# A change to a kernel

A Trainium2 kernel in Tile for eight cores. Each change is traced through the code before it is run; then its result is given, and at the end why.

## The inputs

From the reference program:

~~~python
D_MODEL = 1024
BATCH = 1
SEQ = 256
DEPTH = 2
N_MEM = 256
DN_HEADS = 4
DN_HEAD_DIM = 128
DN_WIDTH = DN_HEADS * DN_HEAD_DIM
DN_CONV = 4
DN_CHUNK = 64
DA_HEADS = 8
DA_HEAD_DIM = 64
DA_WIDTH = DA_HEADS * DA_HEAD_DIM
DA_BRANCHES = ((128, 1), (512, 4), (2048, 16))
DA_BLOCK = 128
MIX_WIDTH = DN_WIDTH + DA_WIDTH
AB_IN = 4 * DN_WIDTH + 2 * DN_HEADS + 3 * DA_WIDTH
SC_WIDTH = D_MODEL
SC_CONV = 3
XA_HEADS = 4
XA_HEAD_DIM = D_MODEL // XA_HEADS
N_EXPERTS = 16
N_GROUPS = 4
EXPERTS_PER_GROUP = N_EXPERTS // N_GROUPS
TOP_K = 2
D_EXPERT = D_MODEL // 2
DEEPNORM_ALPHA = (2 * DEPTH) ** 0.25
DEEPNORM_BETA = (8 * DEPTH) ** -0.25
LN_EPS = 1e-5
RMS_EPS = 1e-6
N_EVEN = (DEPTH + 1) // 2
N_ODD = DEPTH // 2
kernel_name = 'hybrid_deltanet_dilated_shortconv_moe'
_drawn_inputs = setup_float32
def setup_float32(seed: int = 0) -> dict:
    key = jax.random.key(0)
    ks = jax.random.split(key, 24)
    f32 = jnp.float32
    def nrm(k, shape, scale):
        return scale * jax.random.normal(k, shape, f32)
    d = D_MODEL
    dt = jnp.exp(jax.random.uniform(ks[5], (N_EVEN, DN_HEADS), f32, math.log(1e-3), math.log(1e-1)))
    return {
        'x': nrm(ks[0], (BATCH, SEQ, d), 1.0),
        'mem': nrm(ks[1], (BATCH, N_MEM, d), 1.0),
        'ab_w_in': nrm(ks[2], (N_EVEN, d, AB_IN), d ** -0.5),
        'ab_conv_w': nrm(ks[3], (N_EVEN, DN_CONV, 3 * DN_WIDTH), DN_CONV ** -0.5),
        'ab_a_log': jnp.log(jax.random.uniform(ks[4], (N_EVEN, DN_HEADS), f32, 1.0, 16.0)),
        'ab_dt_bias': dt + jnp.log(-jnp.expm1(-dt)),
        'ab_norm_w': 1.0 + nrm(ks[6], (N_EVEN, DN_HEAD_DIM), 0.02),
        'ab_w_out': nrm(ks[7], (N_EVEN, MIX_WIDTH, d), DEEPNORM_BETA * MIX_WIDTH ** -0.5),
        'sc_w_in': nrm(ks[8], (N_ODD, d, 3 * SC_WIDTH), d ** -0.5),
        'sc_conv_w': nrm(ks[9], (N_ODD, SC_CONV, SC_WIDTH), SC_CONV ** -0.5),
        'sc_w_out': nrm(ks[10], (N_ODD, SC_WIDTH, d), DEEPNORM_BETA * SC_WIDTH ** -0.5),
        'xa_w_q': nrm(ks[11], (DEPTH, d, d), d ** -0.5),
        'xa_w_kv': nrm(ks[12], (DEPTH, d, 2 * d), d ** -0.5),
        'xa_w_o': nrm(ks[13], (DEPTH, d, d), DEEPNORM_BETA * d ** -0.5),
        'router_w': nrm(ks[14], (d, N_EXPERTS), d ** -0.5),
        'router_b': nrm(ks[15], (N_EXPERTS,), 0.01),
        'moe_w_gate': nrm(ks[16], (DEPTH, N_EXPERTS, d, D_EXPERT), d ** -0.5),
        'moe_w_up': nrm(ks[17], (DEPTH, N_EXPERTS, d, D_EXPERT), d ** -0.5),
        'moe_w_down': nrm(ks[18], (DEPTH, N_EXPERTS, D_EXPERT, d), DEEPNORM_BETA * D_EXPERT ** -0.5),
        'ln_g': 1.0 + nrm(ks[19], (DEPTH, 3, d), 0.02),
        'ln_b': nrm(ks[20], (DEPTH, 3, d), 0.02),
    }
def setup_float32(seed=0):
    import zlib
    import numpy as np
    out = dict(_drawn_inputs(seed))
    spreads = {}
    factors = {'ab_norm_w': 2.936}
    for name, (base, spread) in spreads.items():
        noise = np.random.default_rng([zlib.crc32(name.encode()), seed]).standard_normal(out[name].shape)
        drawn = base * np.exp(spread * noise) if base else spread * noise
        out[name] = __import__('jax').numpy.asarray(drawn.astype(out[name].dtype))
    for name, factor in factors.items():
        out[name] = (out[name] * factor).astype(out[name].dtype)
    return out
def setup_inputs():
    return {k: jnp.asarray(v).astype(jnp.bfloat16) for k, v in setup_float32(0).items()}
~~~

## The kernel

This version passes the check below. Parts that the changes do not touch are left out, as marked.

~~~python
import numpy as np
import concourse.bass as bass
from concourse import mybir
AX = ("core_a", "core_b", "hbm")
BF = mybir.dt.bfloat16
F16 = mybir.dt.float16
F32 = mybir.dt.float32
ALU = mybir.AluOpType
ACT = mybir.ActivationFunctionType
XY = mybir.AxisListType.X
G8 = [list(range(8))]
ALPHA = float(4.0 ** 0.25)
def input_shard_spec():
    return {
        "ab_a_log": (None, ("core_a", "core_b")),
        "ab_dt_bias": (None, ("core_a", "core_b")),
        "ab_norm_w": (None, "hbm"),
        "sc_w_out": (None, AX, None),
        "xa_w_q": (None, "hbm", ("core_a", "core_b")),
        "xa_w_o": (None, ("core_a", "core_b"), "hbm"),
        "moe_w_gate": (None, AX, None, None),
        "moe_w_up": (None, AX, None, None),
        "moe_w_down": (None, AX, None, None),
    }
def dump(name, ap):
    pass
def _consts():
    i = np.arange(128)
    P, F = np.meshgrid(i, i, indexing="ij")
# ... lines 30 to 63 left out
    for c in range(4):
        bsel[c, c * 32:(c + 1) * 32] = 1.0
    return c32, c16, gsel, bsel
def kernel(tc, ins, outs):
    nc = tc.nc
# ... lines 69 to 76 left out
    V, S, PE, GP, SP = nc.vector, nc.scalar, nc.tensor, nc.gpsimd, nc.sync
    with tc.sbuf_pool(name="cst", bufs=1) as cp, tc.sbuf_pool(name="wk", bufs=1) as wk, \
# ... lines 79 to 82 left out
        def T(shape, dt, name, pool=None, tag=None, bufs=None):
            kw = {}
            if tag:
                kw["tag"] = tag
            if bufs:
                kw["bufs"] = bufs
            return (pool or cur[0]).tile(shape, dt, name=name, **kw)
        def psum(name, dt=F32, tag="ps"):
            n = 512 if dt == F32 else 1024
            return pp.tile([128, n], dt, name=name, tag=tag, bufs=3 if tag == "bg" else 4)
        cols = [0]
        def mm(o, l, r, st, sp, **k):
            cols[0] += int(np.prod(o.shape[1:]))
            return PE.matmul(o, lhsT=l, rhs=r, start=st, stop=sp, **k)
        NOSYNC = mybir.DependencyInfo(mybir.DependencyClass.NoSync, mybir.DependencyReason.DATA)
        SYNC = mybir.DependencyInfo(mybir.DependencyClass.Sync, mybir.DependencyReason.DATA)
        tabs = {"cur": None, "since": []}
        def table(name):
            pl = S.preload_act_table_set(name)
            for i in tabs["since"]:
                tc.add_manual_dep(pl.ins, i.name, NOSYNC, reason="table order")
            tabs["cur"], tabs["since"] = pl.ins, []
        def A(o, i, func, **k):
            r = S.activation(o, i, func, **k)
            tc.add_manual_dep(r.ins, tabs["cur"].name, NOSYNC, reason="table order")
            tabs["since"].append(r.ins)
            return r
        def cpy(o, i, k):
            (V.tensor_copy if k else S.copy)(o, i)
        blk = []
        anchor = [None, None]
        hooks = []
        def hook(n=1):
            for _ in range(n):
                if hooks:
                    next(hooks[0], None)
        wz = T([128, 384], BF, "wz", cp)
        GP.memset(wz[:], 0.0)
        wp = pp.tile([128, 256], F32, name="wp", tag="wp", bufs=1)
        def warm(n):
            for _ in range(n):
                mm(wp[:], wz[:, 0:128], wz[:, 128:384], True, True)
        def idle(n, h=1):
            c = cols[0]
            hook(h)
            warm(n - (cols[0] - c) // 256)
        w_gl = [None]
        def bulk(dst, src, after=None):
            d = SP.dma_start(out=dst, in_=src)
            if after is not None:
                tc.add_manual_dep(d.ins, after.ins.name, SYNC, reason="load window")
            blk.append(d.ins)
# ... lines 135 to 138 left out
        SP.dma_start(out=x_sb[:], in_=ins["x"][0].rearrange("(a p) d -> p a d", p=128))
        c16 = T([128, c16n.shape[1]], F16, "c16", cp)
        S.dma_start(out=c16[:], in_=c16d[:, :])
        cw = T([4, 3, 128], BF, "cw")
        cwd = ins["ab_conv_w"][0]
        S.dma_start(out=cw[:, 0:2, :], in_=cwd[:, 0:1024].rearrange("k (j c) -> k j c", j=2)[:, :, bass.ds(hda * 128, 128)])
        S.dma_start(out=cw[:, 2, 0:64], in_=cwd[:, bass.ds(pida * 64 + 1024, 64)])
        S.dma_start(out=cw[:, 2, 64:128], in_=cwd[:, bass.ds(hda * 128 + ((pida + 1) % 2) * 64 + 1024, 64)])
        win = T([128, 8, 642], BF, "win", tag="win", bufs=1)
        wv = ins["ab_w_in"][0].rearrange("(k p) c -> p k c", p=128)
        def ldw(dst, off, n):
            SP.dma_start(out=win[:, :, dst:dst + n], in_=wv[:, :, off])
# ... lines 151 to 157 left out
        GP.dma_start(out=sm[:, 0:1], in_=ins["ab_a_log"][0:1, 0:1].broadcast_to([128, 1]))
        GP.dma_start(out=sm[:, 1:2], in_=ins["ab_dt_bias"][0:1, 0:1].broadcast_to([128, 1]))
        nwb = T([64, 1], BF, "nwb")
        GP.dma_start(out=nwb[:], in_=ins["ab_norm_w"][0].rearrange("(p o) -> p o", o=1))
        c32 = T([128, c32n.shape[1]], F32, "c32", cp)
        SP.dma_start(out=c32[:, 0:640], in_=c32d[:, 0:640])
        mem = T([128, 2, 1024], BF, "mem", tag="xm", bufs=1)
# ... lines 165 to 171 left out
        def load_xa(l, after=None):
            kvd = ins["xa_w_kv"][l].rearrange("(k p) (j c) -> p k j c", p=128, j=2)
            for j in range(2):
                bulk(wkv[l][:, :, j, :], kvd[:, :, j, bass.ds(hd * 256, 256)], after)
            bulk(wq[l][:], ins["xa_w_q"][l].rearrange("(k p) c -> p k c", p=128), after)
            bulk(wo[l][:], ins["xa_w_o"][l].rearrange("(k p) c -> p k c", p=128), after)
# ... lines 178 to 183 left out
        for c in range(4):
            SP.dma_start(out=xo[c * 32:(c + 1) * 32, :], in_=ins["x"][0, bass.ds(pid * 32, 32), c * 256:(c + 1) * 256])
        gb_s = T([4, 2, 6, 256], BF, "gb_s", cp)
        GP.dma_start(out=gb_s[:, 0], in_=ins["ln_g"].rearrange("l i (c f) -> c (l i) f", c=4))
        GP.dma_start(out=gb_s[:, 1], in_=ins["ln_b"].rearrange("l i (c f) -> c (l i) f", c=4))
        bsel = T([4, 128], F16, "bsel", cp)
        GP.dma_start(out=bsel[:], in_=bseld[:, :])
        gsel = T([16, 2, 128], F16, "gsel", cp)
        SP.dma_start(out=gsel[:], in_=gseld[bass.ds(pid, 1)].rearrange("o e a m -> (o e) a m"))
        rw = T([128, 8, 16], BF, "rw", cp)
        GP.dma_start(out=rw[:], in_=ins["router_w"].rearrange("(k p) e -> p k e", p=128))
        rb16 = T([32, 16], BF, "rb16", cp)
        GP.dma_start(out=rb16[:], in_=ins["router_b"].rearrange("(o e) -> o e", o=1).broadcast_to([32, 16]))
        moe = {}
        def load_moe(l, which, pool, after=None):
            for nm, e in which:
                nk, nf = (4, 1024) if nm == "down" else (8, 512)
                t = T([128, nk, nf], BF, f"m{nm}{l}{e}", wk if (nm, e) in MW[:2] else pool, tag=f"m{nm}{e}", bufs=1)
                bulk(t[:], ins["moe_w_" + nm][l, e].rearrange("(k p) f -> p k f", p=128), after)
                moe[nm, l, e] = t
        MW = [("gate", 0), ("up", 0), ("gate", 1), ("up", 1), ("down", 0), ("down", 1)]
        load_xa(1)
        NW = 2
        load_moe(0, MW[:NW], wk)
        id32, S32, U32, L32, B16 = [c32[:, i * 128:(i + 1) * 128] for i in range(5)]
        lnc = c32[:, 640:1152]
        id16 = c16[:, 0:128]
        Sel = [c16[:, 640 + a * 32:672 + a * 32] for a in range(2)]
        idb = T([128, 128], BF, "idb", cp)
        V.tensor_copy(idb[:], id16)
        eps = T([128, 3], F32, "eps", cp)
        GP.memset(eps[:, 0:1], 1e-6)
        GP.memset(eps[:, 1:2], 1e-5)
        GP.memset(eps[:, 2:3], 1.0)
        onesb = T([128, 128], BF, "onesb", cp)
        GP.memset(onesb[:], 1.0)
        pad = T([128, 3, 260], F16, "pad")
        GP.memset(pad[:, :, 0:3], 0.0)
        chm32 = T([128, 2], F32, "chm32", cp)
        GP.tensor_copy(chm32[:], c16[:, 704:706])
        id2, ME, MT = [T([128, 2, 128], F16, f"msk{i}") for i in range(3)]
        for i, m in zip((0, 3, 4), (id2, ME, MT)):
            for a in range(2):
                GP.tensor_copy(m[:, a, :], c16[:, i * 128:(i + 1) * 128])
        cnt = [0]
        def exchange(dst, src, **pat):
            cnt[0] += 1
            with tc.collective(replica_groups=G8, shared_outs=[dst], sems=1, stream=f"x{cnt[0]}") as cc:
                (r,) = cc.sems
                n = cc.remote_dma_broadcast_einops(dst, src, remote_sem=r, **pat)
                cc.wait_inc(r, n, acquire=[dst])
        gbt = T([128, 6, 2, 256], BF, "gbt", cp)
        gsb = T([4, 128], BF, "gsb", cp)
        GP.tensor_copy(gsb[:], bsel[:])
        def ln_params(i):
            p = psum("gbp", tag="bg")
            mm(p[:, 0:512], gsb[:], gb_s[:, :, i, :], True, True)
            S.copy(gbt[:, i].rearrange("p a f -> p (a f)"), p[:])
        def out_proj(act_t, w):
            rvs = []
            for a in range(2):
                ys = T([128, 1024], F16, f"ysend{a}", wk, tag=f"ysend{a}", bufs=1)
                for h in range(2):
                    p = psum("yp")
                    mm(p[:], act_t[:, a].rearrange("p s t -> p (s t)"), w[:, h * 512:(h + 1) * 512], True, True)
                    cpy(ys[:, h * 512:(h + 1) * 512], p[:], h)
                rvs.append(send_half(a, ys))
            return rvs
        lnq = []
        def send_half(a, ys):
            rv = T([128, 1024], F16, f"yrecv{a}", wk, tag=f"yrecv{a}", bufs=1)
            exchange(rv[:], ys[:], rearrange="R (S p) f -> S (R p) f")
            return rv
        def reduce_to_owner(rvs, nw=13):
            p = psum("ysum")
            for _ in range(2):
                if lnq and nw:
                    ln_params(lnq.pop(0))
            warm(nw)
            for a in range(2):
                for c in range(4):
                    anchor[0] = mm(p[c * 32:(c + 1) * 32, 0:256], Sel[a], rvs[a][:, c * 256:(c + 1) * 256], a == 0, a == 1)
            return p
        def layer_norm(h, y, i, dt=F32):
            t = T([128, 256], F32, "lnt", tag="lnt", bufs=2)
            st = T([128, 2], F32, "lnst", tag="lnst", bufs=2)
            junk = T([128, 256], BF, "lnj", tag="lnj", bufs=1)
            V.scalar_tensor_tensor(out=t[:], in0=h[:], scalar=ALPHA, in1=y[:, 0:256], op0=ALU.mult, op1=ALU.add, accum_out=st[:, 0:1])
            A(junk[:], t[:], ACT.Square, accum_out=st[:, 1:2])
            p = psum("lnp")
            idle(4)
            mm(p[:, 0:2], S32, st[:], True, True)
            idle(9)
            mv = T([128, 4], F32, "lnmv", tag="lnmv", bufs=2)
            V.tensor_scalar(out=mv[:, 2:3], in0=p[:, 0:1], scalar1=p[:, 0:1], scalar2=p[:, 1:2], op0=ALU.mult, op1=ALU.subtract)
            A(mv[:, 3:4], mv[:, 2:3], ACT.Ln, bias=eps[:, 1:2], scale=-1.0)
            A(mv[:, 3:4], mv[:, 3:4], ACT.Exp, scale=-0.5)
            V.scalar_tensor_tensor(out=t[:], in0=t[:], scalar=p[:, 0:1], in1=gbt[:, i, 0, :], op0=ALU.subtract, op1=ALU.mult)
            hn = T([128, 256], dt, "h", tag="h" if dt == F32 else "ho", bufs=2)
            V.scalar_tensor_tensor(out=hn[:], in0=t[:], scalar=mv[:, 3:4], in1=gbt[:, i, 1, :], op0=ALU.mult, op1=ALU.add)
            dump(f"h{i}", hn[:])
            return hn
        def transpose_h(h, lo=False):
            p = psum("htp")
            for f in range(2):
                PE.transpose(p[:, f * 128:(f + 1) * 128], h[:, f * 128:(f + 1) * 128], id32)
            warm(2)
            hi = T([128, 2, 4, 32], F16, "hi", tag="hi", bufs=2)
            S.copy(hi[:].rearrange("p a c t -> p (a c t)"), p[:, 0:256])
            l = None
            if lo:
                l = T([128, 2, 4, 32], F16, "lo", tag="lo", bufs=2)
                V.tensor_tensor(out=l[:].rearrange("p a c t -> p (a c t)"), in0=p[:, 0:256], in1=hi[:].rearrange("p a c t -> p (a c t)"), op=ALU.subtract)
            return hi, l
        def gather_h(hi):
            ha = T([128, 8, 2, 4, 32], F16, "hall", tag="hall", bufs=1)
            exchange(ha[:].rearrange("p r a c t -> p r (a c t)"), hi[:].rearrange("p a c t -> p (a c t)"), repeat="R p f -> S p R f")
            return ha
        def hchunk(ha, k):
            return ha[:, :, k % 2, k // 2, :]
        memT = T([128, 8, 256], BF, "memT", wk)
        def mem_transpose():
            for j in range(2):
                p = psum("mtp", BF, tag="bg")
                pv = p[:].rearrange("p (k t) -> p k t", k=4)
                for k in range(4):
                    for a in range(2):
                        PE.transpose(pv[:, k, a * 128:(a + 1) * 128], mem[:, a, (j * 4 + k) * 128:(j * 4 + k + 1) * 128], idb[:])
                yield
                S.copy(memT[:, j * 4:j * 4 + 2, :], pv[:, 0:2])
                V.tensor_copy(memT[:, j * 4 + 2:j * 4 + 4, :], pv[:, 2:4])
        def xa_prep(l, res):
            kvT = T([128, 2, 2, 256], BF, "kvT", wk, tag="kvT", bufs=1)
            Am = T([128, 4, 256], BF, "Am", wk, tag="Am", bufs=2)
            Bm = T([128, 2, 512], BF, "Bm", wk, tag="Bm", bufs=2)
            res.extend([Am, Bm])
            def proj_kv(j):
                for c in range(2):
                    p = psum("kvp", tag="bg")
                    for k in range(8):
                        mm(p[:, 0:256], wkv[l][:, k, j, c * 128:(c + 1) * 128], memT[:, k, :], k == 0, k == 7)
                    yield
                    cpy(kvT[:, j, c, :], p[:, 0:256], c)
            p = psum("wqp", BF, tag="bg")
            for c in range(2):
                for d in range(4):
                    PE.transpose(p[:, c * 512 + d * 128:c * 512 + (d + 1) * 128], wq[l][:, d, c * 128:(c + 1) * 128], idb[:])
            yield
            wqT = T([128, 2, 4, 128], BF, "wqT", wk, tag="wqT", bufs=1)
            for c in range(2):
                cpy(wqT[:, c].rearrange("p k d -> p (k d)"), p[:, c * 512:(c + 1) * 512], c)
            yield from proj_kv(0)
            yield
            for hh in range(2):
                p = psum("Ap", tag="bg")
                for d in range(2):
                    for c in range(2):
                        mm(p[:, d * 256:(d + 1) * 256], wqT[:, c, hh * 2 + d, :], kvT[:, 0, c, :], c == 0, c == 1)
                yield
# ... lines 343 to 351 left out
        def gather_a(Am):
            Aa = T([128, 8, 4, 256], BF, "Aa", wk, tag="Aa", bufs=1)
            exchange(Aa[:].rearrange("p r d m -> p r (d m)"), Am[:].rearrange("p d m -> p (d m)"), repeat="R p f -> S p R f")
            return Aa
        def gather_b(Bm):
            Ba = T([128, 8, 2, 512], BF, "Ba", wk, tag="Ba", bufs=1)
            exchange(Ba[:].rearrange("p r d m -> p r (d m)"), Bm[:].rearrange("p d m -> p (d m)"), repeat="R p f -> S p R f")
            return Ba
        def cross_attention(hi, Aa, Ba):
            p = psum("xs")
            y = psum("xy")
            for k in range(8):
                for h in range(4):
                    mm(p[h * 32:(h + 1) * 32, 0:256], hi[:, k % 2, k // 2, :], Aa[:, 2 * h + k // 4, k % 4, :], k == 0, k == 7)
            idle(10)
            m = T([128, 2], F32, "xm", tag="xm", bufs=2)
            V.tensor_reduce(out=m[:, 0:1], in_=p[:, 0:256], axis=XY, op=ALU.max, negate=True)
            V.tensor_scalar(out=m[:, 0:1], in0=m[:, 0:1], scalar1=0.0625, scalar2=None, op0=ALU.mult)
            e = T([128, 256], F32, "xe", tag="xe", bufs=1)
            A(e[:], p[:, 0:256], ACT.Exp, bias=m[:, 0:1], scale=0.0625, accum_out=m[:, 1:2])
            V.reciprocal(m[:, 1:2], m[:, 1:2])
            pb = T([128, 256], BF, "xp", tag="xp", bufs=1)
            V.tensor_scalar(out=pb[:], in0=e[:], scalar1=m[:, 1:2], scalar2=None, op0=ALU.mult)
            tp = psum("xtp2", BF)
            for c in range(2):
                PE.transpose(tp[:, c * 128:(c + 1) * 128], pb[:, c * 128:(c + 1) * 128], idb[:])
            pt = T([128, 2, 128], BF, "xpt", tag="xpt", bufs=1)
            V.tensor_copy(pt[:].rearrange("p c t -> p (c t)"), tp[:, 0:256])
            warm(2)
            for k in range(8):
                for c in range(4):
                    mm(y[c * 32:(c + 1) * 32, 0:256], pt[:, k % 2, (k // 2) * 32:(k // 2 + 1) * 32],
                       Ba[:, 2 * (k // 2) + c // 2, k % 2, (c % 2) * 256:(c % 2 + 1) * 256], k == 0, k == 7)
            return y
        rbf = T([32, 16], F32, "rbf", cp)
        GP.tensor_copy(rbf[:], rb16[:])
        def router(hi, lo):
            p = psum("rt")
            for i, s in enumerate((hi, lo)):
                for k in range(8):
                    mm(p[0:32, 0:16], s[:, k % 2, k // 2, :], rw[:, k, :], i == 0 and k == 0, i == 1 and k == 7)
            def R(shape, name):
                return T(shape, F32, name, tag=name, bufs=2)
            m = R([32, 2], "rm")
            V.tensor_reduce(out=m[:, 0:1], in_=p[0:32, 0:16], axis=XY, op=ALU.max, negate=True)
            sc = R([32, 16], "rsc")
            A(sc[:], p[0:32, 0:16], ACT.Exp, bias=m[:, 0:1], accum_out=m[:, 1:2])
            V.reciprocal(m[:, 1:2], m[:, 1:2])
            V.tensor_scalar(out=sc[:], in0=sc[:], scalar1=m[:, 1:2], scalar2=None, op0=ALU.mult)
            s8 = R([32, 4, 8], "rs8")
            scv = sc[:].rearrange("p (g e) -> p g e", g=4)
            rbv = rbf[:].rearrange("p (g e) -> p g e", g=4)
            V.tensor_tensor(out=s8[:, :, 0:4], in0=scv, in1=rbv, op=ALU.add)
            V.tensor_copy(s8[:, :, 4:8], s8[:, :, 0:4])
            pr = R([32, 4, 6], "rpr")
            V.tensor_tensor(out=pr[:, :, 0:4], in0=s8[:, :, 0:4], in1=s8[:, :, 1:5], op=ALU.add)
            V.tensor_tensor(out=pr[:, :, 4:6], in0=s8[:, :, 0:2], in1=s8[:, :, 2:4], op=ALU.add)
            gs = R([32, 6], "rgs")
            V.tensor_reduce(out=gs[:, 0:4], in_=pr[:], axis=XY, op=ALU.max)
# ... lines 411 to 413 left out
            slv = sl[:].rearrange("p (g e) -> p g e", g=4)
            V.tensor_tensor(out=slv, in0=s8[:, :, 0:4], in1=gs[:, 0:4].rearrange("p (g o) -> p g o", o=1).broadcast_to([32, 4, 4]), op=ALU.add)
            m8 = R([32, 8], "rm8")
            V.max(m8[:], sl[:])
# ... lines 418 to 422 left out
            p2 = psum("rtp")
            PE.transpose(p2[0:16, 0:32], ga[:], id32[0:32, 0:32])
            gm = T([16, 32], F16, "rgm", tag="rgm", bufs=2)
            V.tensor_copy(gm[:], p2[0:16, 0:32])
            gl = T([16, 8, 32], F16, "rgl", tag="rgl", bufs=2)
            exchange(gl[:], gm[:], repeat="R p f -> S p R f")
            yield gl
        def moe_layer(l, hi, lo, during):
            ha = gather_h(hi)
            rt = router(hi, lo)
            next(rt)
            warm(12)
# ... lines 435 to 438 left out
            def gated(p, sg, e, fo):
                ug = T([128, 256], F16, "ug", tag="ug", bufs=3)
                V.tensor_tensor(out=ug[:], in0=p[:, 256:512], in1=gbs[e][:], op=ALU.mult)
                V.tensor_tensor(out=hds[e][:, fo].rearrange("p a s t -> p s a t"), in0=ug[:].rearrange("p (s a t) -> p s a t", s=8, a=2),
                                in1=sg[:].rearrange("p (s a t) -> p s a t", s=8, a=2), op=ALU.mult)
            for e in range(2):
                for fo in range(4):
# ... lines 446 to 456 left out
                    if not gbs:
                        pg = psum("gbc")
                        for i in range(2):
                            mm(pg[:, i * 256:(i + 1) * 256], gsel[:, i, :], gl[:].rearrange("p r t -> p (r t)"), True, True)
                        for i in range(2):
                            gb = T([128, 256], F16, f"gbc{i}", tag=f"gbc{i}", bufs=2)
                            w = S.copy(gb[:], pg[:, i * 256:(i + 1) * 256])
                            gbs.append(gb)
                        during(w)
# ... lines 466 to 479 left out
            for e in range(2):
                for a in range(2):
                    ys = T([128, 1024], F16, f"ysend{a}", wk, tag=f"ysend{a}", bufs=1) if e else None
                    for h in range(2):
                        for fo in range(4):
# ... lines 485 to 487 left out
                    if e == 1:
                        rvs.append(send_half(a, ys))
            return reduce_to_owner(rvs)
        mem_ready = {}
        act = T([128, 2, 8, 16], F16, "act")
# ... lines 493 to 495 left out
        epos = {n_: i_ for i_, n_ in enumerate(("N", "Nt", "IN", "N2", "Nt2", "INt2"))}
        def two(name, dt=F16, n=128):
            if name in epos:
                return early[:, epos[name]]
            if dt == F16 and n == 128:
                if not steps:
                    steps.extend([T([128, 20, 2, 128], F16, "step", tag="win", bufs=1), 0])
                steps[1] += 1
                return steps[0][:, steps[1] - 1]
            return T([128, 2, n], dt, name)
        def fl(t):
            return t[:].rearrange("p a c -> p (a c)")
        def pair(p, off, l, r, n=128):
            for a in range(2):
                mm(p[:, off + a * n:off + (a + 1) * n], l[:, a, :], r[:, a, :], True, True)
        man = tc.manual_schedule(engines={mybir.EngineType.PE, mybir.EngineType.Activation, mybir.EngineType.DVE})
        man.__enter__()
        warm(14)
        xT = T([128, 8, 256], BF, "xT")
        for j in range(2):
            p = psum("xtp", BF)
            pv = p[:].rearrange("p (k t) -> p k t", k=4)
            for k in range(4):
                for a in range(2):
                    PE.transpose(pv[:, k, a * 128:(a + 1) * 128], x_sb[:, a, (j * 4 + k) * 128:(j * 4 + k + 1) * 128], idb[:])
            cpy(xT[:, j * 4:j * 4 + 4, :], pv, j == 0)
        warm(8)
# ... lines 523 to 525 left out
        for j in range(3):
            PE.transpose(cwp[:, j * 4:j * 4 + 4], cw[:, j, :], idb[0:4, 0:4])
        V.tensor_copy(cwT[:], cwp[:, 0:12])
        for i in range(4):
# ... lines 530 to 535 left out
        def proj(j):
            p = psum("prj")
            for k in range(8):
                mm(p[:, 0:256], win[:, k, j * 128:(j + 1) * 128], xT[:, k, :], k == 0, k == 7)
            V.tensor_copy(pad[:, j, 3:259], p[:, 0:256])
        vs = T([128, 256], F32, "vs")
        vt = T([128, 256], F32, "vt")
        def conv(j):
            p2 = psum("cnv")
            for tp in range(4):
                mm(p2[:, 0:256], diag[:, j * 4 + tp, :], pad[:, j, tp:tp + 256], tp == 0, tp == 3)
            if j < 2:
                A(qkv[:, j, :], p2[:, 0:256], ACT.Silu)
                V.tensor_tensor(out=sq[:, j, :], in0=qkv[:, j, :], in1=qkv[:, j, :], op=ALU.mult)
            else:
                V.tensor_copy(vs[:], p2[:, 0:256])
                GP.tensor_scalar(out=vt[:], in0=vs[:], scalar1=-40.0, scalar2=None, op0=ALU.max)
        def silu_tail(dst, raw, tmp, n):
            A(tmp[:], tmp[:], ACT.Exp, scale=-1.0)
            A(tmp[:], tmp[:], ACT.Ln, bias=eps[0:n, 2:3])
            A(tmp[:], tmp[:], ACT.Exp, scale=-1.0)
            GP.tensor_tensor(out=dst, in0=raw[:], in1=tmp[:], op=ALU.mult)
# ... lines 558 to 572 left out
        V.tensor_scalar(out=z[:], in0=ba[:, :, 1], scalar1=smf[:, 1:2], scalar2=None, op0=ALU.add)
        za = T([128, 2], F32, "za")
        V.scalar_tensor_tensor(out=za[:], in0=z[:], scalar=-1.0, in1=z[:], op0=ALU.mult, op1=ALU.min)
# ... lines 576 to 590 left out
        def background():
# ... lines 592 to 641 left out
            for kt in range(2):
                for a in range(2):
                    PE.transpose(ptp[:, kt * 256 + a * 128:kt * 256 + a * 128 + 128], pn[:, a, kt * 128:(kt + 1) * 128], id16)
            yield
            V.tensor_copy(pT[:].rearrange("p a k -> p (a k)"), ptp[:, 0:512])
# ... lines 647 to 650 left out
            da_done.append(1)
            S.copy(actv[64:128], pda[64:128, 0:256].rearrange("p (s a t) -> p s a t", s=8, a=2))
            yield
            for _ in xp:
# ... lines 655 to 657 left out
        def fill(n=1, w=4):
            c = cols[0]
            for _ in range(n):
                next(bg, None)
            warm(w - (cols[0] - c) // 256)
        ssp = psum("ssp")
        for j in (1, 0):
            mm(ssp[:, j * 256:(j + 1) * 256], onesb[:], sq[:, j, :], True, True)
        ea = T([128, 1], F32, "ea")
        A(ea[:], smf[:, 0:1], ACT.Exp)
        e1 = T([128, 2], F32, "e1")
        A(za[:], za[:], ACT.Exp)
        A(e1[:], ba[:, :, 0], ACT.Exp, scale=-1.0)
        A(za[:], za[:], ACT.Ln, bias=eps[:, 2:3])
        rn = T([128, 2, 256], F32, "rn")
        rnf = rn[:].rearrange("p a t -> p (a t)")
        A(rnf, ssp[:], ACT.Ln, bias=eps[:, 0:1])
        A(rnf, rnf, ACT.Exp, scale=-0.5)
        silu_tail(qkv[:, 2, :], vs, vt, 128)
        V.scalar_tensor_tensor(out=z[:], in0=z[:], scalar=0.0, in1=za[:], op0=ALU.max, op1=ALU.add)
        gn = T([128, 2], F32, "gn")
        V.tensor_scalar(out=gn[:], in0=z[:], scalar1=ea[:], scalar2=-1.0, op0=ALU.mult, op1=ALU.mult)
        gbc = T([128, 2, 128], F32, "gbc")
        V.tensor_copy(gbc[:], gn[:].rearrange("p (a o) -> p a o", o=1).broadcast_to([128, 2, 128]))
        gp = psum("gp")
        mm(gp[:, 0:2], U32, gn[:], True, True)
        grow = psum("grow")
        for a in range(2):
            mm(grow[:, a * 128:(a + 1) * 128], gbc[:, a, :], U32, True, True)
        mm(gp[:, 2:4], L32, gn[:], True, True)
        V.tensor_scalar(out=e1[:], in0=e1[:], scalar1=1.0, scalar2=None, op0=ALU.add)
        beta = T([128, 2], F32, "beta")
        V.reciprocal(beta[:], e1[:])
        nbeta = T([128, 2], F32, "nbeta")
        V.tensor_scalar(out=nbeta[:], in0=beta[:], scalar1=-1.0, scalar2=None, op0=ALU.mult)
        kn = T([128, 256], F16, "kn")
        qn = T([128, 256], F16, "qn")
        V.tensor_tensor(out=kn[:], in0=qkv[:, 1, :], in1=rn[:, 1, :], op=ALU.mult)
# ... lines 696 to 698 left out
        for a in range(2):
            mm(kk[:, a * 128:(a + 1) * 128], kn[:, a * 128:(a + 1) * 128], kn[:, a * 128:(a + 1) * 128], True, True)
        dlm, dl, dt_ = two("dlm", F32), two("dl", F32), two("dt_", F32)
        for a in range(2):
            V.scalar_tensor_tensor(out=dlm[:, a, :], in0=grow[:, a * 128:(a + 1) * 128], scalar=gcol[:, a:a + 1], in1=B16, op0=ALU.subtract, op1=ALU.max)
        eg = T([128, 2, 2], F32, "eg")
        egrow = T([128, 256], F32, "egrow")
        A(dlm[:], dlm[:], ACT.Exp, scale=-1.0)
        A(eg[:].rearrange("p j a -> p (j a)"), gp[:, 0:4], ACT.Exp)
        for a in range(2):
            V.tensor_scalar(out=dl[:, a, :], in0=grow[:, a * 128:(a + 1) * 128], scalar1=gcol[:, a:a + 1], scalar2=0.0, op0=ALU.subtract, op1=ALU.max)
        fill(2)
        dlE, dti = two("dlE", F32), two("dti", F32)
# ... lines 712 to 715 left out
        for a in range(2):
            PE.transpose(ntp[:, a * 128:(a + 1) * 128], N[:, a, :], id16)
        A(dl[:], dl[:], ACT.Exp, scale=-1.0)
        S.copy(fl(Nt), ntp[:, 0:256])
        GP.tensor_tensor(out=fl(IN), in0=fl(N), in1=fl(id2), op=ALU.add)
        A(egrow[:], grow[:, 0:256], ACT.Exp)
        V.scalar_tensor_tensor(out=qn[:], in0=qkv[:, 0, :], scalar=float(128 ** -0.5), in1=rn[:, 0, :], op0=ALU.mult, op1=ALU.mult)
        fill(1, 0)
# ... lines 724 to 727 left out
        N2, Nt2, INt2 = two("N2"), two("Nt2"), two("INt2")
        S.copy(fl(N2), p1[:, 0:256])
        V.tensor_copy(fl(Nt2), p1b[:, 0:256])
        V.tensor_tensor(out=fl(INt2), in0=p1b[:, 0:256], in1=fl(id2), op=ALU.add)
        for a in range(2):
            V.tensor_scalar(out=dt_[:, a, :], in0=grow[:, a * 128:(a + 1) * 128], scalar1=gcol[:, a:a + 1], scalar2=0.0, op0=ALU.subtract, op1=ALU.min)
        fill()
        p2 = psum("p2")
# ... lines 736 to 740 left out
        V.tensor_copy(fl(N4), p2[:, 0:256])
        S.copy(fl(Nt4), p2b[:, 0:256])
        S.copy(fl(P1), p2b[:, 256:512])
        V.tensor_tensor(out=fl(IN4), in0=p2[:, 0:256], in1=fl(id2), op=ALU.add)
        for a in range(2):
            V.scalar_tensor_tensor(out=dlE[:, a, :], in0=dl[:, a, :], scalar=beta[:, a:a + 1], in1=ME[:, a, :], op0=ALU.mult, op1=ALU.mult)
        V.tensor_tensor(out=fl(E), in0=kk[:, 0:256], in1=fl(dlE), op=ALU.mult)
        kvt = psum("kvt", F16)
        for a in range(2):
            PE.transpose(kvt[:, a * 256 + 128:a * 256 + 256], kn[:, a * 128:(a + 1) * 128], id16)
        tl = T([128, 2, 2], F32, "tl")
        for a in range(2):
            V.tensor_scalar(out=tl[:, a, :], in0=chm32[:], scalar1=eg[:, 1, a:a + 1], scalar2=None, op0=ALU.mult)
        beg = T([128, 2], F32, "beg")
        V.tensor_tensor(out=beg[:], in0=eg[:, 0, :], in1=beta[:], op=ALU.mult)
# ... lines 756 to 760 left out
        for a in range(2):
            PE.transpose(kvt[:, a * 256:a * 256 + 128], qkv[:, 2, a * 128:(a + 1) * 128], id16)
        IN8, P2 = two("IN8"), two("P2")
        V.tensor_tensor(out=fl(IN8), in0=p3[:, 0:256], in1=fl(id2), op=ALU.add)
        S.copy(fl(P2), p3b[:, 0:256])
        rhs = two("rhs", n=256)
        ktail = T([128, 2, 2, 128], F16, "ktail")
# ... lines 768 to 772 left out
        T0 = two("T0")
        S.copy(fl(T0), p4[:, 0:256])
        for a in range(2):
            mm(kk[:, 256 + a * 128:256 + (a + 1) * 128], kn[:, a * 128:(a + 1) * 128], qn[:, a * 128:(a + 1) * 128], True, True)
        A(dt_[:], dt_[:], ACT.Exp)
        GP.tensor_tensor(out=dti[:], in0=dt_[:], in1=MT[:], op=ALU.mult)
        for a in range(2):
# ... lines 780 to 789 left out
        Y0 = two("Y0", n=256)
        V.scalar_tensor_tensor(out=fl(IM), in0=p5[:, 0:256], scalar=-1.0, in1=fl(id2), op0=ALU.mult, op1=ALU.add)
        S.copy(fl(Y0), p5b[:])
        V.tensor_copy(fl(Mt), p5[:, 0:256])
        S.copy(fl(M), p5c[:, 0:256])
        V.tensor_tensor(out=fl(att), in0=kk[:, 256:512], in1=fl(dti), op=ALU.mult)
        fill()
        p6 = [psum(f"p6{a}") for a in range(2)]
        for a in range(2):
            mm(p6[a][:, 0:256], IM[:, a, :], Y0[:, a, :], True, True)
        p6b = psum("p6b")
        pair(p6b, 0, M, Mt)
        Y1, IM2 = two("Y1", n=256), two("IM2")
        S.copy(Y1[:, 0, :], p6[0][:, 0:256])
        V.tensor_copy(Y1[:, 1, :], p6[1][:, 0:256])
        V.tensor_tensor(out=fl(IM2), in0=p6b[:, 0:256], in1=fl(id2), op=ALU.add)
        qdec = two("qdec", F32)
        GP.tensor_tensor(out=fl(qdec), in0=qn[:], in1=egrow[:], op=ALU.mult)
        fill()
        p7 = [psum(f"p7{a}") for a in range(2)]
        for a in range(2):
            mm(p7[a][:, 0:256], IM2[:, a, :], Y1[:, a, :], True, True)
        uw = two("uw", n=256)
        S.copy(uw[:, 0, :], p7[0][:, 0:256])
        V.tensor_copy(uw[:, 1, :], p7[1][:, 0:256])
        u = [uw[:, a, 0:128] for a in range(2)]
        w = [uw[:, a, 128:256] for a in range(2)]
        fill()
        pm = psum("pm")
        ps0 = psum("st")
        mm(ps0[:, 0:128], ktail[:, 0, 0, :], u[0], True, True)
        for i, c in enumerate((1, 2)):
            mm(pm[:, i * 128:(i + 1) * 128], w[c // 2], ktail[:, c // 2, c % 2, :], True, True)
        s1 = T([128, 128], F16, "S1")
        V.tensor_copy(s1[:], ps0[:, 0:128])
        Mn = T([128, 3, 128], F16, "Mn")
        V.tensor_scalar(out=Mn[:, 1:3, :].rearrange("p a c -> p (a c)"), in0=pm[:, 0:256], scalar1=-1.0, scalar2=None, op0=ALU.mult)
        St = [None, s1]
        p8 = psum("p8")
        for a in range(2):
            mm(p8[:, a * 128:(a + 1) * 128], w[a], att[:, a, :], True, True)
        GT = T([128, 256], F16, "GT")
        V.tensor_tensor(out=GT[:], in0=fl(qdec), in1=p8[:, 0:256], op=ALU.subtract)
        sqo = T([128, 256], BF, "sqo", tag="sq", bufs=1)
        po = [psum(f"po{a}") for a in range(2)]
        pss = psum("pss")
        rr = T([64, 256], F32, "rr", tag="zt", bufs=1)
        def state(c):
            a, cc = c // 2, c % 2
            p = psum("st")
            mm(p[:, 0:128], ktail[:, a, cc, :], u[a], True, False)
            mm(p[:, 0:128], Mn[:, c, :], St[c][:], False, True)
            warm(2)
            s = T([128, 128], F16, f"S{c + 1}")
            V.scalar_tensor_tensor(out=s[:], in0=St[c][:], scalar=egrow[:, c * 64 + 63:c * 64 + 64], in1=p[:, 0:128], op0=ALU.mult, op1=ALU.add)
            St.append(s)
        def o_chunk(c):
            a, cc = c // 2, c % 2
            cs = slice(cc * 64, cc * 64 + 64)
            mm(po[a][:, cs], u[a], att[:, a, cs], True, c == 0)
            if c:
                mm(po[a][:, cs], St[c][:], GT[:, c * 64:c * 64 + 64], False, True)
        def o_sq(a):
            A(sqo[:, a * 128:(a + 1) * 128], po[a][:, 0:128], ACT.Square)
        def o_ss(a):
            ts = slice(a * 128, (a + 1) * 128)
            mm(pss[0:64, ts], onesb[:, 0:64], sqo[:, ts], True, True)
        def o_norm(a):
            ts = slice(a * 128, (a + 1) * 128)
            A(rr[:, ts], pss[0:64, ts], ACT.Ln, bias=eps[0:64, 0:1], scale=1.0 / 128)
            A(rr[:, ts], rr[:, ts], ACT.Exp, scale=-0.5)
            V.scalar_tensor_tensor(out=rr[:, ts], in0=rr[:, ts], scalar=nw[:], in1=zs[:, ts], op0=ALU.mult, op1=ALU.mult)
            V.tensor_tensor(out=actv[0:64, a * 4:a * 4 + 4], in0=po[a][0:64, 0:128].rearrange("p (s a t) -> p s a t", s=4, a=2),
                            in1=rr[:, ts].rearrange("p (s a t) -> p s a t", s=4, a=2), op=ALU.mult)
        state(1)
        o_chunk(0)
        o_chunk(1)
        o_sq(0)
        warm(2)
        state(2)
        o_chunk(2)
        warm(3)
        o_ss(0)
        fill(1, 2)
        o_chunk(3)
        o_sq(1)
        warm(3)
        o_ss(1)
        fill(1, 4)
        o_norm(0)
        o_norm(1)
        warm(4)
        while not da_done:
            fill(1, 0)
        ys0 = out_proj(act, wout)
        fill(100)
        A0.append(gather_b(ab0[1]))
        h = T([128, 256], F32, "h", wk, tag="h", bufs=2)
        GP.tensor_copy(h[:], xo[:])
        ab1 = []
        A1 = []
        lnq.extend(range(2, 6))
        for i in range(2):
            ln_params(i)
        hooks.append(xa_prep(1, ab1))
        hook(1)
        dn_cm.__exit__(None, None, None)
        post_cm = tc.sbuf_pool(name="post", bufs=1, reuse_waits="tile")
        post = post_cm.__enter__()
        cur[0] = wk
        y = reduce_to_owner(ys0, 0)
        load_moe(0, MW[NW:4], post, anchor[0])
        h = layer_norm(h, y, 0)
        hi, _ = transpose_h(h)
        hook(1)
        y = cross_attention(hi, *A0)
        hook(1)
        h = layer_norm(h, y, 1)
        hi, lo = transpose_h(h, True)
        late = []
        def during_moe0(w_moe0):
            load_moe(0, MW[4:], post, w_moe0)
            scw = scl["w"] = [T([128, 8, 128], BF, f"scw{j}", post) for j in range(3)]
            sv = ins["sc_w_in"][0].rearrange("(k p) c -> p k c", p=128)
            for j in range(3):
                bulk(scw[j][:], sv[:, :, bass.ds(pid * 128 + 1024 * j, 128)], w_moe0)
            scc = scl["c"] = T([3, 128], BF, "scc", post)
            bulk(scc[:], ins["sc_conv_w"][0][:, bass.ds(pid * 128, 128)], w_moe0)
            scwo = scl["o"] = T([128, 1024], BF, "scwo", post)
            bulk(scwo[:], ins["sc_w_out"][0], w_moe0)
            late.append(w_moe0)
        scl = {}
        y = moe_layer(0, hi, lo, during_moe0)
        h = layer_norm(h, y, 2)
        hi, _ = transpose_h(h)
        ha = gather_h(hi)
        scw, scc, scwo = scl["w"], scl["c"], scl["o"]
        warm(14)
        p = psum("sccp", BF)
        PE.transpose(p[:, 0:3], scc[:], idb[0:3, 0:3])
        sct = T([128, 3], F32, "sct")
        V.tensor_copy(sct[:], p[:, 0:3])
        scd = T([128, 3, 128], F16, "scd", post)
        gh = T([128, 258], F16, "gh", post)
        GP.memset(gh[:, 0:2], 0.0)
        for tp in range(3):
            V.tensor_scalar(out=scd[:, tp, :], in0=id16, scalar1=sct[:, tp:tp + 1], scalar2=None, op0=ALU.mult)
        pj = []
        for j in (1, 2, 0):
            p = psum("scp")
            for k in range(8):
                anchor[0] = mm(p[:, 0:256], scw[j][:, k, :], hchunk(ha, k), k == 0, k == 7)
            if not pj:
                load_moe(1, MW[:1], None, anchor[0])
            pj.append(p)
        gc = T([128, 256], F32, "gc", post)
        S.copy(gc[:], pj[0][:, 0:256])
        V.tensor_tensor(out=gh[:, 2:258], in0=gc[:], in1=pj[1][:, 0:256], op=ALU.mult)
        cv = psum("cv")
        for tp in range(3):
            mm(cv[:, 0:256], scd[:, tp, :], gh[:, tp:tp + 256], tp == 0, tp == 2)
        warm(8)
        gb_ = T([128, 256], F32, "gb_", post)
        S.copy(gb_[:], pj[2][:, 0:256])
        act1 = T([128, 2, 8, 16], F16, "act1")
        V.tensor_tensor(out=act1[:].rearrange("p a s t -> p s a t"), in0=cv[:, 0:256].rearrange("p (s a t) -> p s a t", s=8, a=2),
                        in1=gb_[:].rearrange("p (s a t) -> p s a t", s=8, a=2), op=ALU.mult)
        y = reduce_to_owner(out_proj(act1, scwo), 8)
        load_moe(1, MW[1:5], post, anchor[0])
        h = layer_norm(h, y, 3)
        hi, _ = transpose_h(h)
        y = cross_attention(hi, *A1)
        h = layer_norm(h, y, 4)
        hi, lo = transpose_h(h, True)
        y = moe_layer(1, hi, lo, lambda w: load_moe(1, MW[5:], post, w))
        ho = layer_norm(h, y, 5, BF)
        man.__exit__(None, None, None)
        hf = T([128, 8, 256], BF, "hf")
        exchange(hf[:], ho[:], repeat="R p f -> S p R f")
        ov = out[0].rearrange("(r t) (c f) -> c t r f", r=8, c=4)
        for c in range(4):
            (SP if c % 2 else S).dma_start(out=ov[c], in_=hf[c * 32:(c + 1) * 32, :, :])
        post_cm.__exit__(None, None, None)
~~~

## The check

Each version is built for the chip and then run in the instruction-level simulator with its race detector on. The run must end, and the outputs must be finite and agree with the reference within bounds. A version can fail by a data race, a semaphore race, a deadlock, NaN or inf, wrong values, a read of memory that it has not written, or a refusal by the build. The simulator fills memory that was never written with NaN and refuses most reads of bytes that still belong to an earlier tile. Tile gives a tile its slot at its first write; tiles of one tag take their slots in the order in which the code first writes them, while other ready work may be reordered; a deadlock over slots is found when the kernel is built.

## Change 1, to the kernel above

~~~diff
--- before.py
+++ after.py
@@ -233,6 +233,8 @@
                 n = cc.remote_dma_broadcast_einops(dst, src, remote_sem=r, **pat)
                 cc.wait_inc(r, n, acquire=[dst])
         gbt = T([128, 6, 2, 256], BF, "gbt", cp)
+        nS32 = T([128, 128], F32, "nS32", cp)
+        GP.tensor_scalar(out=nS32[:], in0=S32, scalar1=-1.0, scalar2=None, op0=ALU.mult)
         gsb = T([4, 128], BF, "gsb", cp)
         GP.tensor_copy(gsb[:], bsel[:])
         def ln_params(i):
@@ -264,7 +266,7 @@
                 for c in range(4):
                     anchor[0] = mm(p[c * 32:(c + 1) * 32, 0:256], Sel[a], rvs[a][:, c * 256:(c + 1) * 256], a == 0, a == 1)
             return p
-        def layer_norm(h, y, i, dt=F32):
+        def ln_stats(h, y, i):
             t = T([128, 256], F32, "lnt", tag="lnt", bufs=2)
             st = T([128, 2], F32, "lnst", tag="lnst", bufs=2)
             junk = T([128, 256], BF, "lnj", tag="lnj", bufs=1)
@@ -273,28 +275,40 @@
             p = psum("lnp")
             idle(4)
             mm(p[:, 0:2], S32, st[:], True, True)
-            idle(9)
+            mm(p[:, 2:3], nS32[:], st[:, 0:1], True, True)
+            return t, p
+        def ln_scale(t, p, i):
             mv = T([128, 4], F32, "lnmv", tag="lnmv", bufs=2)
-            V.tensor_scalar(out=mv[:, 2:3], in0=p[:, 0:1], scalar1=p[:, 0:1], scalar2=p[:, 1:2], op0=ALU.mult, op1=ALU.subtract)
-            A(mv[:, 3:4], mv[:, 2:3], ACT.Ln, bias=eps[:, 1:2], scale=-1.0)
-            A(mv[:, 3:4], mv[:, 3:4], ACT.Exp, scale=-0.5)
+            V.tensor_scalar(out=mv[:, 2:3], in0=p[:, 0:1], scalar1=p[:, 2:3], scalar2=p[:, 1:2], op0=ALU.mult, op1=ALU.add)
+            GP.tensor_scalar(out=mv[:, 3:4], in0=mv[:, 2:3], scalar1=1e-5, scalar2=-0.5, op0=ALU.add, op1=ALU.pow)
             V.scalar_tensor_tensor(out=t[:], in0=t[:], scalar=p[:, 0:1], in1=gbt[:, i, 0, :], op0=ALU.subtract, op1=ALU.mult)
-            hn = T([128, 256], dt, "h", tag="h" if dt == F32 else "ho", bufs=2)
-            V.scalar_tensor_tensor(out=hn[:], in0=t[:], scalar=mv[:, 3:4], in1=gbt[:, i, 1, :], op0=ALU.mult, op1=ALU.add)
-            dump(f"h{i}", hn[:])
+            return mv[:, 3:4]
+        def layer_norm_out(h, y, i):
+            t, p = ln_stats(h, y, i)
+            r = ln_scale(t, p, i)
+            hn = T([128, 256], BF, "ho")
+            V.scalar_tensor_tensor(out=hn[:], in0=t[:], scalar=r, in1=gbt[:, i, 1, :], op0=ALU.mult, op1=ALU.add)
             return hn
-        def transpose_h(h, lo=False):
-            p = psum("htp")
+        def layer_norm(h, y, i, lo=False):
+            t, p = ln_stats(h, y, i)
+            pt = psum("htp")
+            idle(6)
+            r = ln_scale(t, p, i)
+            D = T([128, 128], F32, "lnD", tag="lnD", bufs=1)
+            S.mul(D[:], id32, r)
             for f in range(2):
-                PE.transpose(p[:, f * 128:(f + 1) * 128], h[:, f * 128:(f + 1) * 128], id32)
+                mm(pt[:, f * 128:(f + 1) * 128], gbt[:, i, 1, f * 128:(f + 1) * 128], idb[:], True, False)
+                mm(pt[:, f * 128:(f + 1) * 128], t[:, f * 128:(f + 1) * 128], D[:], False, True)
             warm(2)
             hi = T([128, 2, 4, 32], F16, "hi", tag="hi", bufs=2)
-            S.copy(hi[:].rearrange("p a c t -> p (a c t)"), p[:, 0:256])
+            S.copy(hi[:].rearrange("p a c t -> p (a c t)"), pt[:, 0:256])
             l = None
             if lo:
                 l = T([128, 2, 4, 32], F16, "lo", tag="lo", bufs=2)
-                V.tensor_tensor(out=l[:].rearrange("p a c t -> p (a c t)"), in0=p[:, 0:256], in1=hi[:].rearrange("p a c t -> p (a c t)"), op=ALU.subtract)
-            return hi, l
+                V.tensor_tensor(out=l[:].rearrange("p a c t -> p (a c t)"), in0=pt[:, 0:256], in1=hi[:].rearrange("p a c t -> p (a c t)"), op=ALU.subtract)
+            hn = T([128, 256], F32, "h", tag="h", bufs=2)
+            V.scalar_tensor_tensor(out=hn[:], in0=t[:], scalar=r, in1=gbt[:, i, 1, :], op0=ALU.mult, op1=ALU.add)
+            return hn, hi, l
         def gather_h(hi):
             ha = T([128, 8, 2, 4, 32], F16, "hall", tag="hall", bufs=1)
             exchange(ha[:].rearrange("p r a c t -> p r (a c t)"), hi[:].rearrange("p a c t -> p (a c t)"), repeat="R p f -> S p R f")
@@ -899,13 +913,11 @@
         cur[0] = wk
         y = reduce_to_owner(ys0, 0)
         load_moe(0, MW[NW:4], post, anchor[0])
-        h = layer_norm(h, y, 0)
-        hi, _ = transpose_h(h)
+        h, hi, _ = layer_norm(h, y, 0)
         hook(1)
         y = cross_attention(hi, *A0)
         hook(1)
-        h = layer_norm(h, y, 1)
-        hi, lo = transpose_h(h, True)
+        h, hi, lo = layer_norm(h, y, 1, True)
         late = []
         def during_moe0(w_moe0):
             load_moe(0, MW[4:], post, w_moe0)
@@ -920,8 +932,7 @@
             late.append(w_moe0)
         scl = {}
         y = moe_layer(0, hi, lo, during_moe0)
-        h = layer_norm(h, y, 2)
-        hi, _ = transpose_h(h)
+        h, hi, _ = layer_norm(h, y, 2)
         ha = gather_h(hi)
         scw, scc, scwo = scl["w"], scl["c"], scl["o"]
         warm(14)
@@ -956,13 +967,11 @@
                         in1=gb_[:].rearrange("p (s a t) -> p s a t", s=8, a=2), op=ALU.mult)
         y = reduce_to_owner(out_proj(act1, scwo), 8)
         load_moe(1, MW[1:5], post, anchor[0])
-        h = layer_norm(h, y, 3)
-        hi, _ = transpose_h(h)
+        h, hi, _ = layer_norm(h, y, 3)
         y = cross_attention(hi, *A1)
-        h = layer_norm(h, y, 4)
-        hi, lo = transpose_h(h, True)
+        h, hi, lo = layer_norm(h, y, 4, True)
         y = moe_layer(1, hi, lo, lambda w: load_moe(1, MW[5:], post, w))
-        ho = layer_norm(h, y, 5, BF)
+        ho = layer_norm_out(h, y, 5)
         man.__exit__(None, None, None)
         hf = T([128, 8, 256], BF, "hf")
         exchange(hf[:], ho[:], repeat="R p f -> S p R f")
~~~

### Trace

1. Hunks in diff order.
 - Hunk 1: new constant `nS32` [128,128] F32 in `cp`, written by GpSimd from `S32`, a slice of `c32`.
 - Hunk 2: `layer_norm` is split; `ln_stats` keeps `t`, `st`, `junk` and the `lnp` bank.
 - Hunk 3: a second matmul fills `lnp` column 2; `idle(9)` leaves this place. `ln_scale` replaces Ln and Exp by a GpSimd add and pow on `mv`. `layer_norm_out` uses a tile `ho`. The new `layer_norm` takes over the transpose: `htp` bank, new `D` (tag `lnD`, bufs=1), two matmuls per half, `hi`, `lo`, then `hn` (tag `h`, bufs=2).
 - Hunks 4 to 6: the calls for i = 0..4 take three results; i = 5 calls `layer_norm_out`.

2. `nS32`: who writes its source? `S32` is `c32[:, 128:256]`, filled by `SP.dma_start(out=c32[:, 0:640], ...)`, traced earlier, and the name `S32` is bound before the new line. GpSimd reads SBUF and writes SBUF, which it may. That DMA follows only input loads, so a GpSimd wait on it cannot close a cycle. Tile derives the wait.

3. Statistics matmuls. `mm(p[:, 0:2], S32, st[:], True, True)` then `mm(p[:, 2:3], nS32[:], st[:, 0:1], True, True)`. Does the second start flag damage columns 0 and 1? The Trainium skill's PSUM page says `first_mm` clears bits over the bank, not data, and the first group is already complete. Column 0 is the mean, column 1 the mean square, column 2 the negative mean. Both are TensorE writes on one queue, and the Vector reads come after both through Tile's dependencies. `st` has both columns written, by `accum_out` of the Vector op and of the Square, before the first matmul.

4. Variance. Old: mean·mean − E, negated by `scale=-1.0` in Ln. New: `p[:, 0:1]` times `p[:, 2:3]` plus `p[:, 1:2]`, that is −mean² + E, the variance with positive sign. Then GpSimd computes (var + 1e-5)^−0.5, the same as exp(−0.5·ln(var + 1e-5)). Is a base below zero possible? The rows are residual sums with variance of order one, so cancellation is far from −1e-5. The Vector instruction has one PSUM tensor input and two pointer scalars; the same page says pointer scalars do not count against the one-PSUM-input limit. GpSimd touches only `mv`, in SBUF, so its lack of a PSUM port does not matter. Whether `pow` is accepted there, the Trainium skill does not say; nothing printed refuses it.

5. Order on `mv`: Vector writes column 2, GpSimd reads it and writes column 3, then ScalarE and Vector read column 3. These are cross-engine accesses of one tile, so Tile emits the waits. The manual schedule names PE, Activation and DVE; GpSimd stays with Tile, and the dependencies remain. Could the pow sit behind a collective wait on GpSimd and hang? All cores run one program and the pow precedes its consumers in trace order; a wait for an earlier exchange depends on sends produced earlier on every core. No backward edge appears in the printed lines.

6. `S.mul(D[:], id32, r)`: `r` is [128,1], `id32` [128,128] F32. Row q of D becomes r[q] on the diagonal. An ACTIVATE accepts a per-partition scale. It bypasses `A`, so no table-order edge exists. Does that matter? The skill's ScalarE page puts copy and identity in every set, so any loaded table serves a plain multiply. Removing Ln and Exp removes their entries in `tabs["since"]`, and nothing reads those two results now.

7. Transpose arithmetic. TensorE gives lhsT.T @ rhs. For f = 0, `gbt[:, i, 1, 0:128]` against `idb` gives beta transposed, [f, token]. Then `t[:, 0:128]` against D gives sum over q of t[q,f]·r[q]·δ, that is t[token,f]·r[token]. The sum equals hn transposed. Operand types: BF with BF, then F32 with F32; both write the fp32 bank. `t` at that time is already (t − mean)·gamma, since `ln_scale` is traced earlier and PE waits on it.

8. Accumulation flags in `pt`. Sequence: f=0 start on columns 0-127, f=0 add, f=1 start on columns 128-255, f=1 add. Does f=1's start break f=0? It clears bank bits, but f=0's add was issued before, and the TensorE page has MATMULs start and complete in program order. No `warm` falls inside a group, and `warm` writes another tile, `wp`. `hi` and `lo` read after the last matmul.

9. Precision into the router. Formerly the transpose moved the Vector result; now b + t·r is formed by the PE in fp32, and zeros add nothing. `lo` = pt − hi restores what fp16 drops. The residual path `hn` uses the same t, r and gbt on Vector. Any difference is rounding size, well under the F16 rounding used elsewhere, though a routing tie could in principle flip.

10. `gbt` ownership, now also read by PE. i = 0 and 1: `for i in range(2): ln_params(i)`. `reduce_to_owner(ys0, 0)` has nw = 0 and pops none. The reduce in the first MoE pops 2 and 3, used by LN 2 and LN 3; the one with nw = 8 pops 4 and 5, used by LN 4 and LN 5. All precede their reads.

11. PSUM slots, tag `ps`, 4 buffers. Within one norm: `ysum` (or `xy`), `lnp`, `htp`. `pt = psum("htp")` stands before `idle(6)`, but its slot comes at the first matmul. y's last read is the first Vector op of `ln_stats`. `lnp`'s last reader is in `ln_scale`, traced before `htp`'s first write. Three slots suffice and no live holder blocks a fourth.

12. Hooks. Old norm: `idle(4)` and `idle(9)`, two hook steps. New norm: `idle(4)` and `idle(6)`, again two. So `xa_prep(1, ab1)` advances as far as before by each point for i = 0..4. LN 5 loses one, at the end of the program. The hooks use tag `bg`, so they take no `ps` slot. Parts of `xa_prep` are left out; the step count does not change.

13. SBUF slots. `lnt` and `lnmv` have 2 buffers, one used per norm. `lnD` has 1: the next `S.mul` waits for the previous norm's matmuls, long earlier in trace. `h` has 2: the new hn and the old h, whose last read is in `ln_stats`. `ho` is one BF tile in `wk`, and `exchange(hf[:], ho[:])` reads it. Growth is 512 B for `nS32` and 512 B for D, less 512 B as `ho` goes from two buffers to one: about 512 B net per partition. The total cannot be formed from the printed lines.

14. Callers: `h, hi, _` for 0, 2, 3 and `h, hi, lo` with True for 1 and 4 match the returned triple. No remaining printed call uses the removed `transpose_h`. `dump` did nothing.

15. Weighing. No race, stale read or sign error was found. The riskiest new access is the two-part accumulation into `pt`; it closes because `mm(pt..., t..., D[:], False, True)` directly follows its own start for each half. Remaining doubt lies in builder acceptance of pow on GpSimd, 512 B of space and a routing tie. The forecast is a pass.

Verdict before the run: it passes the check (chance of passing: 85 in 100).

### Result

The version was refused by the build.

~~~text
AssertionError: tensor_scalar on nc.gpsimd: op0=add and op1=pow must each be one of bypass, add, subtract, mult, max, min, is_equal, is_gt, is_ge, is_le, is_lt, the Pool engine's TENSOR_SCALAR op set (neuron-cc: NCC_IXCG966 "Instruction engine check failed (Pool)"; a bit-vector op pair is a Vector-engine-only form there, NCC_IBIR766). not_equal and the bit-vector ops run on nc.vector.tensor_scalar; divide, pow, mod and abs_max on neither engine's tensor_scalar
~~~

## Trying a fix

The message names one instruction: a `tensor_scalar` on `nc.gpsimd` with op0=add and op1=pow. Change 1 adds it in `ln_scale`, `GP.tensor_scalar(out=mv[:, 3:4], ..., scalar1=1e-5, scalar2=-0.5, op0=ALU.add, op1=ALU.pow)`. Add is in the printed Pool op set, pow is not. Steps 4 and 15 left its acceptance open. The message rules out pow on the Vector engine's `tensor_scalar` too, so moving the line to `V` cannot help. A repair must compute (variance + 1e-5)^-0.5 otherwise. ScalarE's Ln and Exp already did so. Column 2 of `mv` is now the positive variance, -mean² + E, so Ln takes it with its default scale and bias `eps[:, 1:2]`; the old `scale=-1.0` would negate it. No other printed line uses pow; `nS32` uses only mult.

~~~diff
--- before.py
+++ after.py
@@ -281,5 +281,6 @@
             mv = T([128, 4], F32, "lnmv", tag="lnmv", bufs=2)
             V.tensor_scalar(out=mv[:, 2:3], in0=p[:, 0:1], scalar1=p[:, 2:3], scalar2=p[:, 1:2], op0=ALU.mult, op1=ALU.add)
-            GP.tensor_scalar(out=mv[:, 3:4], in0=mv[:, 2:3], scalar1=1e-5, scalar2=-0.5, op0=ALU.add, op1=ALU.pow)
+            A(mv[:, 3:4], mv[:, 2:3], ACT.Ln, bias=eps[:, 1:2])
+            A(mv[:, 3:4], mv[:, 3:4], ACT.Exp, scale=-0.5)
             V.scalar_tensor_tensor(out=t[:], in0=t[:], scalar=p[:, 0:1], in1=gbt[:, i, 0, :], op0=ALU.subtract, op1=ALU.mult)
             return mv[:, 3:4]
~~~

Both activations ran in the passing kernel at the same point, so the table loads around each norm still fit them, and `A` restores their table-order edges. `S.mul` and `hn` follow them and read `mv` column 3 through Tile's waits. No tile is added. What the refusal may have hidden: acceptance of `S.mul` with a per-partition operand, the space for `nS32` and `D`, and the mixed BF and F32 accumulation into `htp`. These look sound, so a pass is expected. Chance of passing: 83 in 100.

The patched version was refused by the build.

~~~text
ValueError: Not enough space for pool "dn" with 61.6875 kb per partition, max_allocated=0 in MemoryType.SB. There was 61.40625 kb per partition left
Pool allocated at kernel.py:81
~~~

### A second try, on top of the first

The pow refusal is gone; the first cause and patch stand, and a second fault that it hid shows. Pool `dn` asks for 61.6875 kb per partition and 61.40625 kb are left: 0.28125 kb, or 288 bytes, short. Change 1 added `nS32` in `cp` and `D` in `cur[0]`, which is `wk` at the norms, 128 F32 values or 512 bytes each. `ho` gave back 512 of them. The net 512 bytes, counted in step 13, exceed what was free. A repair has to take at least 288 bytes from the pools that live beside `dn`. `D` is first written in the norm after `reduce_to_owner(ys0, 0)`, when `dn` is closed and `post` open, so it can live in `post`. `nS32` sits in `cp`, is made early by GpSimd and can stay.

~~~diff
--- before.py
+++ after.py
@@ -296,5 +296,5 @@
             idle(6)
             r = ln_scale(t, p, i)
-            D = T([128, 128], F32, "lnD", tag="lnD", bufs=1)
+            D = T([128, 128], F32, "lnD", post, tag="lnD", bufs=1)
             S.mul(D[:], id32, r)
             for f in range(2):
~~~

Moving 512 bytes out of `wk` leaves 61.90625 kb for `dn`, 224 bytes more than it asks. The printed tiles of `post`, four expert weights of 8 KiB and the short-convolution tiles, come to about 44 kb, so `post` likely has room. `D` may wait for old `dn` tiles on its bytes, but their uses are traced before that pool closes. Still untested is the mixed accumulation, so a pass is likely, not sure. Chance of passing: 82 in 100.

The patched version passed the check.

The run confirms that `ACT.Ln` and `ACT.Exp` in place of the pow, and `D` in `post`, pass the check; the patched version was not run on a chip. Both refusals are cured. The second try says that a repair must take at least 288 bytes from the pools beside `dn`; shrinking `dn` itself by as much would also meet the rule. The patch gives up the removal of those two activations; the fused transpose and `nS32` stay. The room in `post` was an estimate over left-out lines, marked as likely, and the run bears it out. `S.mul` and the mixed accumulation ran within the whole, not alone.

## Why change 1 failed

Two build rules decide the case. GpSimd's `tensor_scalar` takes each op from a fixed set, which the builder states in its refusal. Before the change the norm reached the inverse root by activations, so it never asked GpSimd for that op.

Pools open together share each partition, and a pool is refused when its whole size does not fit in what is left. The earlier version held neither `nS32` nor `D`. A tile needed only after `dn` has closed need not be counted beside it.

On a chip. The build refuses this version, so no program exists and nothing reaches a chip.

The trace in hindsight. Step 4 had the right line and closed it wrongly: "nothing printed refuses it." A missing rule was taken as permission, and step 15 left the matter as a small doubt.

The refusal prints the exact op list; before the run, knowledge of the builder's rule was needed. The printed code did give a warning. The printed `GP.tensor_scalar` calls outside that line use `max` and `mult`, and the earlier norm reached the inverse root through `ACT.Ln` and `ACT.Exp`, so no printed instruction vouched for `pow`.

Step 13 counted the net 512 B rightly, and the second refusal shows that this growth mattered: 224 B had been free before the change. As the step says, the total could not be formed from the printed lines; `D`, first written after `dn` has closed, could still have been placed by lifetime.

Step 9 claimed more than it showed. The fused transpose ran in the patched version and the outputs agreed within bounds, but no run isolates the error of the float32 matmul with `D`. Step 7's algebra and step 8's flag order hold on recount.

To carry over. When a change introduces an ALU op on an engine's `tensor_scalar`, check both `op0` and `op1` against the set that engine accepts for that instruction. When it adds tiles, count the net bytes for each pool, and place a tile that is needed late in a pool that opens late.
